# A change to a kernel

A Trainium2 kernel in Tile. Each change is traced through the code before it is run; then its result is given, and at the end why.

## The inputs

From the reference program:

~~~python
D_MODEL = 1024
BATCH = 1
SEQ = 2048
DEPTH = 1
MIX_WIDTH = D_MODEL
HG_HEADS = 4
HG_DK = 128
HG_DV = 128
HG_KEY_WIDTH = HG_HEADS * HG_DK
HG_VAL_WIDTH = HG_HEADS * HG_DV
HG_CHUNK = 64
ATT_HEADS = 8
ATT_KV_HEADS = 2
ATT_GROUP = ATT_HEADS // ATT_KV_HEADS
ATT_HD = 64
ATT_Q_WIDTH = ATT_HEADS * ATT_HD
ATT_KV_WIDTH = ATT_KV_HEADS * ATT_HD
WINDOW = 128
ATT_BLOCK = 128
HG_COLS = 2 * HG_KEY_WIDTH + 2 * HG_VAL_WIDTH
ATT_COLS = ATT_Q_WIDTH + 2 * ATT_KV_WIDTH
IN_COLS = HG_COLS + ATT_COLS
D_FF = 2816
CONV_W = 3
EPS = 1e-6
kernel_name = "hymba_hgrn2_swa_sink_convffn"
_drawn_inputs = setup_inputs
def setup_inputs(seed: int = 0) -> dict:
    key = jax.random.key(seed)
    ks = jax.random.split(key, 16)
    f32 = jnp.float32
    nrm = lambda k, shape, s: jax.random.normal(k, shape, f32) * s
    return {
        "x": jax.random.normal(ks[0], (BATCH, SEQ, D_MODEL), f32),
        "norm_mix_w": 1.0 + nrm(ks[1], (DEPTH, D_MODEL), 0.02),
        "w_in": nrm(ks[2], (DEPTH, D_MODEL, IN_COLS), D_MODEL ** -0.5),
        "b_attn": nrm(ks[3], (DEPTH, ATT_COLS), 0.02),
        "lb_logits": nrm(ks[4], (DEPTH + 1, HG_KEY_WIDTH), 0.1),
        "hg_norm_w": 1.0 + nrm(ks[5], (DEPTH, HG_DV), 0.02),
        "sinks": nrm(ks[6], (DEPTH, ATT_HEADS), 0.5),
        "w_out": nrm(ks[7], (DEPTH, MIX_WIDTH, D_MODEL), MIX_WIDTH ** -0.5),
        "norm_ffn_w": 1.0 + nrm(ks[8], (DEPTH, D_MODEL), 0.02),
        "w_gate": nrm(ks[9], (DEPTH, D_MODEL, D_FF), D_MODEL ** -0.5),
        "w_up": nrm(ks[10], (DEPTH, D_MODEL, D_FF), D_MODEL ** -0.5),
        "conv_w": nrm(ks[11], (DEPTH, CONV_W, D_FF), CONV_W ** -0.5),
        "conv_b": nrm(ks[12], (DEPTH, D_FF), 0.02),
        "w_down": nrm(ks[13], (DEPTH, D_FF, D_MODEL), D_FF ** -0.5),
        "final_norm_w": 1.0 + nrm(ks[14], (D_MODEL,), 0.02),
    }
def setup_inputs(seed=0):
    import zlib
    import numpy as np
    out = dict(_drawn_inputs(seed))
    spreads = {}
    factors = {'norm_mix_w': 2.805,
     'b_attn': 12.252,
     'hg_norm_w': 5.616,
     'sinks': 64.0,
     'norm_ffn_w': 4.266,
     'conv_b': 5.941,
     'final_norm_w': 23.56}
    for name, (base, spread) in spreads.items():
        noise = np.random.default_rng([zlib.crc32(name.encode()), seed]).standard_normal(out[name].shape)
        drawn = base * np.exp(spread * noise) if base else spread * noise
        out[name] = __import__('jax').numpy.asarray(drawn.astype(out[name].dtype))
    for name, factor in factors.items():
        out[name] = (out[name] * factor).astype(out[name].dtype)
    return out
~~~

## The kernel

This version passes the check below. Parts that the changes do not touch are left out, as marked.

~~~python
import math
from contextlib import ExitStack
import concourse.bass as bass
import concourse.tile as tile
from concourse import mybir
from concourse._compat import with_exitstack
F32 = mybir.dt.float32
F32R = mybir.dt.float32r
U32 = mybir.dt.uint32
I32 = mybir.dt.int32
AF = mybir.ActivationFunctionType
ALU = mybir.AluOpType
AX = mybir.AxisListType
PSUM = bass.MemoryType.PSUM
P = 128
D = 1024
KT = D // P
S = 2048
HALF = 1024
NH = S // HALF
TT = HALF // P
NB = HALF // 512
HG = 4
ATT_J = 4
HD = 64
FF = 2816
FT = FF // P
EPS = 1e-6
GROUPS = [4, 4, 3]
OPS = ["B11", "T1", "B21", "T2", "T3", "B22", "T4"]
QUADS = ["A11", "A12", "A21", "A22"]
PRODUCTS = [("P1", "A11", "B11"), ("P5", "S1", "T1"), ("P2", "A12", "B21"), ("P6", "S2", "T2"),
            ("P7", "S3", "T3"), ("P3", "S4", "B22"), ("P4", "A22", "T4")]
ORDER = [0, 1, 2, 3, 4, 5, 6]
LAST = [0, 3, 4, 6, 2, 1, 5]
LEVELS = [1, 2, 4, 8, 16, 32, 64]
NEG = -1.0e30
UT = 5
RAW = 3
VB = 2
@with_exitstack
def hymba_layer(ctx: ExitStack, tc: tile.TileContext, a: dict, out: bass.AP):
    nc = tc.nc
    def pool(name, bufs=1, space=None, stack=ctx, **kw):
        if space is not None:
            kw["space"] = space
        return stack.enter_context(tc.tile_pool(name=name, bufs=bufs, **kw))
    cp = pool("const")
    xp = pool("x")
    wp = pool("w")
    hp = pool("h")
    sp = pool("small", bufs=2)
# ... lines 53 to 55 left out
    atp = pool("atp", bufs=2, space=PSUM)
    spaces = {"mm": mmp, "hg": hgp, "at": atp}
    def ps(kind, name):
        return spaces[kind].tile([P, 512], F32, tag=kind, name=name)
    aux = ("hg", "at")
    def halves():
        return [(b, slice(b * 512, (b + 1) * 512)) for b in range(NB)]
    nmw = cp.tile([P, KT], F32, name="nmw")
    nc.scalar.dma_start(nmw, a["norm_mix_w"])
    ones = cp.tile([P, P], F32, name="ones")
    nc.vector.memset(ones, 1.0)
    warm = cp.tile([P, 1], F32, name="warm")
    nc.scalar.activation(warm, ones[:, 0:1], AF.Sigmoid)
    ident = cp.tile([P, P], F32, name="ident")
    nc.gpsimd.memset(ident, 1.0)
    nc.gpsimd.affine_select(out=ident, in_=ident, compare_op=ALU.is_equal, fill=0.0,
                            base=0, pattern=[[-1, P]], channel_multiplier=1)
    state = cp.tile([P, HG, P], F32, name="state")
    nc.vector.memset(state, 0.0)
    halo = cp.tile([P, FT, 2], F32, name="halo")
    nc.vector.memset(halo, 0.0)
    kc = cp.tile([P, P], F32, name="kcarry")
    vc = cp.tile([P, P], F32, name="vcarry")
    class C:
        pass
    def constants():
        C.own = cp.tile([P, P], F32, name="own")
        C.ownT = cp.tile([P, P], F32, name="ownT")
        C.prevT = cp.tile([P, P], F32, name="prevT")
        for t, op, sgn in ((C.own, ALU.is_ge, 1), (C.ownT, ALU.is_ge, -1), (C.prevT, ALU.is_gt, 1)):
            nc.gpsimd.memset(t, 1.0)
            nc.gpsimd.affine_select(out=t, in_=t, compare_op=op, fill=0.0, base=0,
                                    pattern=[[-sgn, P]], channel_multiplier=sgn)
        C.lmask = {}
        for m in LEVELS[:5]:
            t = cp.tile([P, 64], F32, name=f"lmask{m}")
            nb = 64 // m
            nc.gpsimd.memset(t, 1.0)
            nc.gpsimd.affine_select(out=t, in_=t, compare_op=ALU.is_ge, fill=0.0, base=0,
                                    pattern=[[-2 * m, nb], [0, m]], channel_multiplier=1)
            nc.gpsimd.affine_select(out=t, in_=t, compare_op=ALU.is_ge, fill=0.0, base=m - 1,
                                    pattern=[[2 * m, nb], [0, m]], channel_multiplier=-1)
            C.lmask[m] = t
        battn = C.battn = cp.tile([P, 6], F32, name="battn")
        nc.scalar.dma_start(battn, a["b_attn"])
        C.bq = cp.tile([P, ATT_J], F32, name="bq")
        nc.vector.tensor_scalar(C.bq, battn[:, 0:ATT_J], 0.125, None, op0=ALU.mult)
        C.hgw = cp.tile([P, 1], F32, name="hgw")
        nc.scalar.dma_start(C.hgw, a["hg_norm_w"])
        C.sinkb = cp.tile([P, ATT_J, 2], F32, name="sinkb")
        nc.scalar.dma_start(C.sinkb.rearrange("p j k -> p (j k)"), a["sinks"].to_broadcast([P, 8]))
        C.nfw = cp.tile([P, KT], F32, name="nfw")
        nc.scalar.dma_start(C.nfw, a["norm_ffn_w"])
        C.fnw = cp.tile([P, KT], F32, name="fnw")
        nc.scalar.dma_start(C.fnw, a["final_norm_w"])
        C.cw = cp.tile([P, FT, 4], F32, name="cw")
        nc.scalar.dma_start(C.cw, a["conv"])
        lbl = cp.tile([P, 2, HG], F32, name="lbl")
        nc.scalar.dma_start(lbl, a["lb_logits"])
        lbm = cp.tile([P, HG], F32, name="lbm")
        nc.vector.tensor_tensor(lbm, lbl[:, 0], lbl[:, 1], op=ALU.max)
        lbe = cp.tile([P, 2, HG], F32, name="lbe")
        nc.vector.tensor_tensor(lbe, lbl, lbm.unsqueeze(1).to_broadcast([P, 2, HG]), op=ALU.subtract)
        nc.scalar.activation(lbe, lbe, AF.Exp)
        nc.vector.tensor_tensor(lbm, lbe[:, 0], lbe[:, 1], op=ALU.add)
        nc.vector.reciprocal(lbm, lbm)
        C.lb = cp.tile([P, HG], F32, name="lb")
        nc.vector.tensor_tensor(C.lb, lbe[:, 0], lbm, op=ALU.mult)
        C.omlb = cp.tile([P, HG], F32, name="omlb")
        nc.vector.tensor_scalar(C.omlb, C.lb, -1.0, 1.0, op0=ALU.mult, op1=ALU.add)
    def rsqrt(ss, n, scale, keep=None):
        ms = sp.tile([P, n], F32, tag=f"ms{n}", name="ms")
        nc.vector.tensor_scalar(ms, ss, scale, EPS, op0=ALU.mult, op1=ALU.add)
        y = sp.tile([P, n], F32, tag=f"y{n}{keep}", name="y")
# ... lines 130 to 133 left out
        t = sp.tile([P, n], F32, tag=f"t{n}", name="t")
# ... lines 135 to 139 left out
    def raw4(src):
        t = wp.tile([P, D], F32, tag="raw", name="raw", bufs=RAW)
        nc.sync.dma_start(t, src)
        return t
    def prep(src, pl=None):
        raw = raw4(src)
        if pl is None:
            hi = wp.tile([P, D], F32R, tag="hi", name="whi", bufs=2)
            lo = wp.tile([P, D], F32R, tag="lo", name="wlo", bufs=2)
        else:
            hi = pl.tile([P, D], F32R, tag="wdh", name="wdh", bufs=3)
            lo = pl.tile([P, D], F32R, tag="wdl", name="wdl", bufs=3)
        nc.scalar.copy(hi, raw)
        nc.gpsimd.tensor_tensor(lo, raw, hi.bitcast(F32), op=ALU.subtract)
        return hi, lo
    def unit(src, X, name, order=range(KT), kind="mm", then={}):
        hi, lo = src if isinstance(src, tuple) else prep(src)
        o = [ps(aux[b] if kind == "aux" else kind, f"{name}{b}") for b in range(NB)]
        order = list(order)
        for i, kt in enumerate(order):
            if i in then:
                then[i]()
            wh, wl = hi[:, kt * P:(kt + 1) * P], lo[:, kt * P:(kt + 1) * P]
            xh, xl = X[kt]
            for w, x, f, l in ((wh, xh, kt == order[0], False), (wh, xl, False, False),
                               (wl, xh, False, kt == order[-1])):
                for b, bs in halves():
                    nc.tensor.matmul(o[b], w, x[:, bs], start=f, stop=l)
        return o
    def new_x():
        return (xp.tile([P, HALF], F32R, tag="xh", name="XH", bufs=KT),
                xp.tile([P, HALF], F32R, tag="xl", name="XL", bufs=KT))
    def split(src, w=None, eng=None):
        h, l = new_x()
        if w is None:
            nc.scalar.copy(h, src)
            (eng or nc.gpsimd).tensor_tensor(l, src, h.bitcast(F32), op=ALU.subtract)
        else:
            nc.scalar.activation(h, src, AF.Identity, scale=w)
            nc.vector.scalar_tensor_tensor(l, src, w, h.bitcast(F32), op0=ALU.mult, op1=ALU.subtract)
        return h, l
    class Stats:
        def __init__(self, acc, sq=None, eng=None):
            self.acc, self.sq, self.eng, self.k = acc, sq, eng or [nc.vector], 0
        def add(self, src):
            t = self.acc if self.k == 0 else self.sq() if self.sq else src
            nc.scalar.activation(t, src, AF.Square)
            if self.k:
                self.eng[self.k % len(self.eng)].tensor_tensor(self.acc, self.acc, t, op=ALU.add)
            self.k += 1
        def inverse(self, keep):
            n = self.acc.shape[-1]
            nt = n // P
            st = ps("hg", "pst")
            for c in range(nt):
                nc.tensor.matmul(st[:, c:c + 1], self.acc[:, c * P:(c + 1) * P], ones[:, 0:1],
                                 start=True, stop=True)
            rs = self.rs = rsqrt(st[:, 0:nt], nt, 1.0 / D, keep)
            dg = self.acc
            return nc.vector.tensor_tensor(dg.rearrange("p (c t) -> p c t", t=P),
                                    ident.unsqueeze(1).to_broadcast([P, nt, P]),
                                    rs.unsqueeze(2).to_broadcast([P, nt, P]), op=ALU.mult)
        def spread(self):
            n = self.acc.shape[-1]
            w = min(n, 512)
            pbs = []
            for b in range(n // w):
                pb = ps(aux[b % 2], "pinv")
                pbs.append(pb)
                nc.tensor.matmul(pb[:, 0:w], ones, self.acc[:, b * w:(b + 1) * w], start=True, stop=True)
                nc.scalar.copy(self.acc[:, b * w:(b + 1) * w], pb[:, 0:w])
            return pbs
    def inv_tile():
        return xp.tile([P, HALF], F32, tag="inv", name="invb", bufs=2)
    def slot(name):
        return hp.tile([P, HALF], F32, tag="m", name=name, bufs=KT)
    def load(hf, X, stage, W=None):
        st = Stats(inv_tile(), eng=[nc.vector, nc.gpsimd] if hf else None)
        for kt in range(KT):
            if W is not None and kt < 2:
                W.append(prep(a["w_att"][ATT_J + kt]))
            x = stage()
            nc.sync.dma_start(x, a["xT"][kt, :, hf * HALF:(hf + 1) * HALF])
            X.append(split(x, nmw[:, kt:kt + 1]))
            st.add(x)
            yield st
    def first_unit(X, W, i, then={}):
        return unit(W[i] if W else a["w_att"][ATT_J + i], X, "kv", then=then)
    def att_keys(hf, kv, invb, p):
        kT = p.tile([P, P + HALF], F32, name="kT")
        V = p.tile([P, 1 + TT, P], F32, name="V")
        if hf:
            nc.vector.tensor_copy(kT[:, 0:P], kc)
            nc.vector.tensor_copy(V[:, 0], vc)
        vT = p.tile([P, HALF], F32, tag="f", name="vT", bufs=2)
        for jj, dst in ((ATT_J, kT[:, P:]), (ATT_J + 1, vT)):
            o = kv[jj - ATT_J]
            for b, bs in halves():
                nc.vector.tensor_tensor(dst[:, bs], o[b], invb[:, bs], op=ALU.mult)
                nc.scalar.activation(dst[:, bs], dst[:, bs], AF.Identity, bias=C.battn[:, jj:jj + 1])
        for b in range(NB):
            pv = ps("at", "pv")
            for i in range(4):
                t0 = (b * 4 + i) * P
                nc.tensor.transpose(pv[:, i * P:(i + 1) * P], vT[:, t0:t0 + P], ident)
            nc.scalar.copy(V[:, 1 + 4 * b:5 + 4 * b].rearrange("p a b -> p (a b)"), pv)
        if hf + 1 < NH:
            nc.vector.tensor_copy(kc, kT[:, HALF:HALF + P])
            nc.vector.tensor_copy(vc, V[:, TT])
        return kT, V
    def attend(hf, j, X, invb, kT, V, mix, p):
        o = unit(a["w_att"][j], X, "q")
        qT = slot(f"att{j}")
        for b, bs in halves():
            nc.vector.scalar_tensor_tensor(qT[:, bs], o[b], 0.125, invb[:, bs], op0=ALU.mult, op1=ALU.mult)
            nc.scalar.activation(qT[:, bs], qT[:, bs], AF.Identity, bias=C.bq[:, j:j + 1])
        yield
        scs = []
        for g in range(NB):
            sc = p.tile([P, 2, 4, P], F32, tag="sc", name="sc", bufs=2)
            for i0 in (0, 2):
                for kv in range(2):
                    r = slice(kv * HD, (kv + 1) * HD)
                    pb = ps("at", "psc")
                    first = hf == 0 and g == 0 and i0 == 0
                    for i in range(2):
                        n = g * 4 + i0 + i
                        if first and i == 0:
                            nc.tensor.matmul(pb[:, P:2 * P], qT[r, n * P:(n + 1) * P],
                                             kT[r, (n + 1) * P:(n + 2) * P], start=True, stop=True)
                        else:
                            nc.tensor.matmul(pb[:, i * 256:(i + 1) * 256], qT[r, n * P:(n + 1) * P],
                                             kT[r, n * P:(n + 2) * P], start=True, stop=True)
                    pv = pb.rearrange("p (i w k) -> p i w k", i=2, w=2)
                    dst = sc[:, kv, i0:i0 + 2]
                    if first:
                        nc.vector.memset(dst[:, 0], NEG)
                        nc.scalar.copy(dst[:, 1], pv[:, 1, 0])
                    else:
                        nc.scalar.copy(dst, pv[:, :, 0])
                    nc.vector.copy_predicated(
                        dst, C.own.bitcast(U32).unsqueeze(1).to_broadcast([P, 2, P]), pv[:, :, 1])
            m = p.tile([P, 2, 4], F32, tag="mx", name="m", bufs=2)
            nc.vector.tensor_reduce(m.rearrange("p a b -> p (a b)"),
                                    sc.rearrange("p a b c -> p (a b) c"), axis=AX.X, op=ALU.max)
            sk = C.sinkb[:, j].unsqueeze(2).to_broadcast([P, 2, 4])
            nc.vector.tensor_tensor(m, m, sk, op=ALU.max)
            es = p.tile([P, 2, 4], F32, tag="es", name="es", bufs=2)
            nc.vector.tensor_tensor(es, sk, m, op=ALU.subtract)
            nc.vector.tensor_scalar(m, m, -1.0, None, op0=ALU.mult)
            den = p.tile([P, 2, 4], F32, tag="den", name="den", bufs=2)
            for kv in range(2):
                for i in range(4):
                    nc.scalar.activation(sc[:, kv, i], sc[:, kv, i], AF.Exp, bias=m[:, kv, i:i + 1],
                                         accum_out=den[:, kv, i:i + 1])
            nc.scalar.activation(es, es, AF.Exp)
            nc.vector.tensor_tensor(den, den, es, op=ALU.add)
            nc.vector.reciprocal(den, den)
            nc.vector.tensor_tensor(sc, sc, den.unsqueeze(3).to_broadcast([P, 2, 4, P]), op=ALU.mult)
            scs.append(sc)
        yield
        for g, sc in enumerate(scs):
            po = p.tile([P, 2, 4, P], F32, tag="pp", name="po", bufs=2)
            pp = p.tile([P, 2, 4, P], F32, tag="pp", name="pp", bufs=2)
            for kv in range(2):
                pt = ps("at", "ppt")
                for i in range(4):
                    nc.tensor.transpose(pt[:, i * P:(i + 1) * P], sc[:, kv, i], ident)
                ptv = pt.rearrange("p (i q) -> p i q", i=4)
                for dst, mk in ((po, C.ownT), (pp, C.prevT)):
                    nc.vector.tensor_tensor(dst[:, kv], ptv, mk.unsqueeze(1).to_broadcast([P, 4, P]), op=ALU.mult)
            oT = ps("at", "poT")
            for kv in range(2):
                r = slice(kv * HD, (kv + 1) * HD)
                for i in range(4):
                    n = g * 4 + i
                    noprev = hf == 0 and n == 0
                    nc.tensor.matmul(oT[r, i * P:(i + 1) * P], V[:, n + 1, r], po[:, kv, i],
                                     start=True, stop=noprev)
                    if not noprev:
                        nc.tensor.matmul(oT[r, i * P:(i + 1) * P], V[:, n, r], pp[:, kv, i],
                                         start=False, stop=True)
            gs = slice(g * 512, (g + 1) * 512)
            if j < ATT_J - 1:
                nc.scalar.copy(qT[:, gs], oT)
                mix[4 + j] = qT
            else:
                if g == 0:
                    mix[4 + j] = new_x()
                h, l = mix[4 + j]
                nc.scalar.copy(h[:, gs], oT)
                nc.vector.tensor_tensor(l[:, gs], oT, h[:, gs].bitcast(F32), op=ALU.subtract)
            yield
    def hgrn(hf, h, X, invb, vs, mix, p, fu=None):
        fu = fu or unit(a["w_f"][h], X, "f")
        f = p.tile([P, HALF], F32, tag="f", name="f", bufs=2)
        for b, bs in halves():
            nc.vector.tensor_tensor(f[:, bs], fu[b], invb[:, bs], op=ALU.mult)
            nc.scalar.activation(f[:, bs], f[:, bs], AF.Sigmoid)
        qu = unit(a["w_q"][h], X, "hq")
        q = slot(f"hg{h}")
        for b, bs in halves():
            nc.vector.scalar_tensor_tensor(q[:, bs], qu[b], 128.0 ** -0.5, invb[:, bs], op0=ALU.mult, op1=ALU.mult)
        nc.vector.tensor_scalar(f, f, C.omlb[:, h:h + 1], C.lb[:, h:h + 1], op0=ALU.mult, op1=ALU.add)
        yield
        K = p.tile([P, HALF], F32, tag="K", name="K", bufs=1)
        nc.vector.tensor_scalar(K, f, -1.0, 1.0, op0=ALU.mult, op1=ALU.add)
        Q = p.tile([P, HALF], F32, tag="Q", name="Q", bufs=1)
        nc.vector.tensor_tensor(Q, q, f, op=ALU.mult)
        ST = p.tile([P, TT, P], F32, tag="t4", name="ST", bufs=2)
        for b in range(NB):
            pd = ps("hg", "pdiag")
            for i in range(4):
                c = slice((b * 4 + i) * P, (b * 4 + i + 1) * P)
                nc.tensor.matmul(pd[:, i * P:(i + 1) * P], K[:, c], q[:, c], start=True, stop=True)
            nc.vector.tensor_tensor(ST[:, 4 * b:4 * b + 4], pd.rearrange("p (i t) -> p i t", i=4),
                                    ident.unsqueeze(1).to_broadcast([P, 4, P]), op=ALU.mult)
        def gate():
            gu = unit(a["w_g"][h], X, "g")
            s = p.tile([P, HALF], F32, tag="f", name="sg", bufs=2)
            for b, bs in halves():
                nc.vector.tensor_tensor(q[:, bs], gu[b], invb[:, bs], op=ALU.mult)
                nc.scalar.activation(s[:, bs], q[:, bs], AF.Sigmoid)
                nc.gpsimd.tensor_tensor(q[:, bs], q[:, bs], s[:, bs], op=ALU.mult)
        if h == HG - 1:
            gate()
            yield
        F = f
        for m in LEVELS:
# ... lines 369 to 372 left out
            Fv = F.rearrange("p (b w) -> p b w", w=2)
            pl = ps("hg", "plev")
            if m < 32:
                for c in range(TT):
                    nc.tensor.matmul(pl[:, c * 64:(c + 1) * 64], K[:, c * P:(c + 1) * P],
                                     Qv[:, c * nbc:(c + 1) * nbc, 1], start=True, stop=True)
            else:
                for c in range(TT):
                    for s0 in range(0, P, 2 * m):
                        nc.tensor.matmul(pl[s0:s0 + m, c * m:(c + 1) * m], K[:, c * P + s0:c * P + s0 + m],
                                         Q[:, c * P + s0 + m:c * P + s0 + 2 * m], start=True, stop=True)
            nc.vector.tensor_tensor(Qv[:, :, 1], Qv[:, :, 1], Fv[:, :, 0:1].to_broadcast([P, nb, m]), op=ALU.mult)
            nc.vector.tensor_tensor(Kv[:, :, 0], Kv[:, :, 0], Fv[:, :, 1:2].to_broadcast([P, nb, m]), op=ALU.mult)
            Fn = p.tile([P, nb], F32, tag=f"F{m}", name=f"F{m}", bufs=1)
            nc.vector.tensor_tensor(Fn, Fv[:, :, 0], Fv[:, :, 1], op=ALU.mult)
            F = Fn
            if m < 32:
                dst = ST.rearrange("p c (b w m) -> p c b w m", w=2, m=m)[:, :, :, 1]
                mk = C.lmask[m].bitcast(U32).rearrange("p (b m) -> p b m", m=m)
                nc.vector.copy_predicated(dst, mk.unsqueeze(1).to_broadcast([P, TT, nbc, m]),
                                          pl.rearrange("p (c b m) -> p c b m", c=TT, m=m))
                continue
            for s0 in range(0, P, 2 * m):
                nc.scalar.copy(ST[s0:s0 + m, :, s0 + m:s0 + 2 * m],
                               pl[s0:s0 + m, 0:TT * m].rearrange("p (c m) -> p c m", c=TT))
        yield
        v = vs[h]
        Kn = p.tile([P, TT, P], F32, tag="t4", name="Kn", bufs=2)
        for b in range(NB):
            pk = ps("hg", "pkn")
            for i in range(4):
                c = slice((b * 4 + i) * P, (b * 4 + i + 1) * P)
                nc.tensor.transpose(pk[:, i * P:(i + 1) * P], K[:, c], ident)
            nc.scalar.copy(Kn[:, 4 * b:4 * b + 4].rearrange("p a b -> p (a b)"), pk)
        SS = p.tile([P, TT, P], F32, tag="SS", name="SS", bufs=1)
        for b in range(NB):
            pu = ps("hg", "pu")
            for i in range(4):
                c = 4 * b + i
# ... lines 412 to 422 left out
        on = p.tile([P, TT, P], F32, tag="t4", name="on", bufs=2)
        ss = p.tile([P, TT], F32, tag="ss", name="ss", bufs=2)
        po = [ps("hg", "po") for _ in range(NB)]
# ... lines 426 to 437 left out
        for b, bs in halves():
            nc.vector.tensor_tensor(on[:, 4 * b:4 * b + 4], po[b].rearrange("p (i t) -> p i t", i=4),
                                    rs[:, 4 * b:4 * b + 4].unsqueeze(2).to_broadcast([P, 4, P]), op=ALU.mult)
        for b, bs in halves():
            pt = ps("hg", "pot")
# ... lines 443 to 451 left out
    def project_v(hf, pr, X, rs, p):
        v = [p.tile([P, TT, P], F32, tag="v", name="v", bufs=VB) for _ in range(2)]
        parts = [prep(a["w_v"][pr, s]) for s in range(2)]
        for tt in range(TT):
            o = ps("mm", "pvv")
            t = slice(tt * P, (tt + 1) * P)
            for kt in range(KT):
                hi, lo = parts[kt // 4]
                xh, xl = X[kt]
                c = slice((kt % 4) * 256, (kt % 4 + 1) * 256)
                nc.tensor.matmul(o[:, 0:256], xh[:, t], hi[:, c], start=kt == 0, stop=False)
                nc.tensor.matmul(o[:, 0:256], xl[:, t], hi[:, c], start=False, stop=False)
                nc.tensor.matmul(o[:, 0:256], xh[:, t], lo[:, c], start=False, stop=kt == KT - 1)
            for i in range(2):
                nc.scalar.activation(v[i][:, tt], o[:, i * P:(i + 1) * P], AF.Identity, scale=rs[:, tt:tt + 1])
        return v
    def split_into(h, l, src, eng=None):
        nc.scalar.copy(h, src)
        (eng or nc.gpsimd).tensor_tensor(l, src, h.bitcast(F32), op=ALU.subtract)
    class Operands:
        def __init__(self, p):
            self.p, self.t = p, {}
        def get(self, op, i):
            if (op, i // 2) not in self.t:
                if op in ("B11", "T1", "B21"):
                    pl, tags, n = self.p, ("xh2", "xl2"), 6
                else:
                    pl, tags, n = xp, ("xh", "xl"), KT
                self.t[op, i // 2] = [pl.tile([P, 2, 512], F32R, tag=t, name=op, bufs=n) for t in tags]
            h, l = self.t[op, i // 2]
            return h[:, i % 2], l[:, i % 2]
    def out_proj(hf, M, p):
        order = [0, 4, 1, 5, 2, 6, 7, 3]
        lo, hi = slice(0, 512), slice(512, HALF)
        acc = inv_tile()
        st = Stats(acc)
        sts = [Stats(acc[:, bs], lambda: p.tile([P, 512], F32, tag="ut", name="sq", bufs=UT)) for _, bs in halves()]
# ... lines 489 to 491 left out
        for d in range(KT):
            x = p.tile([P, HALF], F32, tag="ga", name="xres", bufs=2)
# ... lines 494 to 499 left out
            k = dp.tile([P, HALF], F32, name=f"keep{hf}{d}")
# ... lines 501 to 504 left out
            if d < 4:
                split_into(*ops.get("B11", d), t[:, lo])
                t1 = p.tile([P, 512], F32, tag="ut", name="t1", bufs=UT)
# ... lines 508 to 521 left out
    def prep_pair(src1, src2):
        r1, r2 = raw4(src1), raw4(src2)
        lo, hi = slice(0, 512), slice(512, D)
        def ring():
            return (wp.tile([P, D], F32R, tag="hi", name="whi", bufs=2),
                    wp.tile([P, D], F32R, tag="lo", name="wlo", bufs=2))
        def m(name, shape, dt=F32R):
            return hp.tile(shape, dt, tag="m", name=name, bufs=KT)
        A = ring()
        split_into(*A, r1)
        S = m("S", [P, D], F32)
        nc.vector.tensor_tensor(S[:, lo], r2[:, lo], r2[:, hi], op=ALU.add)
        nc.vector.tensor_tensor(S[:, hi], S[:, lo], r1[:, lo], op=ALU.subtract)
        B = m("Sh", [P, D]), m("Sl", [P, D])
# ... lines 536 to 538 left out
        R = ring()
# ... lines 540 to 545 left out
    def pair_unit(W, ops, p, evac):
        kinds = iter(("mm", "hg", "mm", "at") * 2)
        def prod(w, t):
            wh, wl = W[w]
            o = ps(next(kinds), w)
            for i in range(4):
                xh, xl = ops.get(t, i)
                ws = slice(i * P, (i + 1) * P)
                nc.tensor.matmul(o, wh[:, ws], xh, start=i == 0, stop=False)
                nc.tensor.matmul(o, wh[:, ws], xl, start=False, stop=False)
                nc.tensor.matmul(o, wl[:, ws], xh, start=False, stop=i == 3)
            return o
        def tmp(name):
            return p.tile([P, 512], F32, tag="ut", name=name, bufs=UT)
        s1, s5, u2, u3 = tmp("s1"), tmp("s5"), tmp("u2"), tmp("u3")
# ... lines 561 to 567 left out
        nc.vector.tensor_tensor(u2, o, s1, op=ALU.add)
# ... lines 569 to 577 left out
    def gate_up(hf, ops, hs, p):
        acts = {(g, op): dp.tile([P, n, 512], F32, name=f"act{hf}{g}{op}") for g, n in enumerate(GROUPS) for op in OPS}
        lo, hi = slice(0, 512), slice(512, HALF)
        invb = hs.acc
        srcs = [w[2 * pr:2 * pr + 2] for pr in range(FT // 2) for w in (a["w_gate"], a["w_up"])]
        nxt = prep_pair(srcs[0][0], srcs[0][1])
        for pr in range(FT // 2):
            f0 = 2 * pr
            W, nxt = nxt, None
            ga = [p.tile([P, 2 + HALF], F32, tag="ga", name="ga", bufs=2) for _ in range(2)]
            def gate(i, j, x, y, _):
                dst = ga[i][:, 2 + j * 512:2 + (j + 1) * 512]
                iv = invb[:, j * 512:(j + 1) * 512]
                if y is not None:
                    nc.vector.tensor_tensor(dst, x, y, op=ALU.add)
                    x = dst
                nc.gpsimd.tensor_tensor(dst, x, iv, op=ALU.mult)
# ... lines 595 to 614 left out
            def up(i, j, x, y, t):
                dst = ys[i][:, j * 512:(j + 1) * 512]
                if y is not None:
                    t = t if t is not None else p.tile([P, 512], F32, tag="ut", name="c11", bufs=UT)
                    nc.vector.tensor_tensor(t, x, y, op=ALU.add)
                    x = t
                nc.vector.tensor_tensor(dst, x, dst, op=ALU.mult)
            W = nxt
# ... lines 623 to 625 left out
            def keep(pr=pr, y1=ys[0], y2=ys[1]):
                g = max(k for k in range(len(GROUPS)) if sum(GROUPS[:k]) <= pr)
                dst = {op: acts[g, op][:, pr - sum(GROUPS[:g])] for op in OPS}
                tt = slot("T13")
                nc.sync.dma_start(dst["B11"], y1[:, lo])
                nc.sync.dma_start(dst["B21"], y2[:, lo])
                nc.sync.dma_start(dst["B22"], y2[:, hi])
                nc.gpsimd.tensor_tensor(tt[:, lo], y1[:, hi], y1[:, lo], op=ALU.subtract)
                nc.sync.dma_start(dst["T1"], tt[:, lo])
                nc.vector.tensor_tensor(tt[:, hi], y2[:, hi], y1[:, hi], op=ALU.subtract)
                nc.sync.dma_start(dst["T3"], tt[:, hi])
                nc.vector.tensor_tensor(y1[:, lo], tt[:, hi], y1[:, lo], op=ALU.add)
                nc.sync.dma_start(dst["T2"], y1[:, lo])
                nc.vector.tensor_tensor(y2[:, lo], y2[:, lo], y1[:, lo], op=ALU.subtract)
                nc.sync.dma_start(dst["T4"], y2[:, lo])
# ... lines 641 to 643 left out
    def down(hf, kept, acts, keep, p):
        lo, hi = slice(0, 512), slice(512, HALF)
# ... lines 646 to 648 left out
        def lower(l, src, h):
            turn[0] += 1
            eng = nc.vector if turn[0] % 3 == 0 else nc.gpsimd
            eng.tensor_tensor(l, src, h.bitcast(F32), op=ALU.subtract)
        def both(shape, name, own):
            pl, tags, n = (xp, ("xh", "xl"), KT) if own else (wp, ("hi", "lo"), 2)
            return [pl.tile(shape, F32R, tag=t, name=name + t, bufs=n) for t in tags]
        def act_op(g, op):
            G, r = GROUPS[g], []
            for i in range(0, G, 2):
                n = min(2, G - i)
                raw = wp.tile([P, n, 512], F32, tag="raw", name="raw", bufs=RAW)
                nc.sync.dma_start(raw, acts[g, op][:, i:i + n])
                h, l = both([P, n, 512], "act", True)
                nc.scalar.copy(h, raw)
                lower(l, raw, h)
                r += [(h[:, k], l[:, k]) for k in range(n)]
            return r
        quads = {}
        def w_op(g, op):
            n = 2 * GROUPS[g] * P
            def q(name):
                if (g, name) not in quads:
                    quads[g, name] = [p.tile([P, n], F32, tag=t, name="wr", bufs=6) for t in ("xh2", "xl2")]
                    if name[0] == "A":
                        for b in range(2):
                            nc.sync.dma_start(quads[g, name][b], a[f"w_down{g}"][QUADS.index(name), b])
                return quads[g, name]
            src, r = [], []
            for b in range(2):
                if op in ("S1", "S2") and (g, "S1") not in quads:
                    for i in range(2):
                        nc.vector.tensor_tensor(q("S1")[i], q("A21")[i], q("A22")[i], op=ALU.add)
                if op == "S1":
                    t = q("S1")[b]
                elif op == "S2":
                    if g + 1 < len(GROUPS):
                        quads[g, "S2"] = q("S1")
                    t = q("S2")[b]
                    nc.vector.tensor_tensor(t, q("S1")[b], q("A11")[b], op=ALU.subtract)
                elif op == "S3":
                    t = q("A21")[b]
                    nc.vector.tensor_tensor(t, q("A11")[b], t, op=ALU.subtract)
                elif op == "S4":
                    t = q("A12")[b]
                    nc.vector.tensor_tensor(t, t, q("S2")[b], op=ALU.subtract)
                else:
                    t = q(op)[b]
                h, l = both([P, n], "wd", b == 0)
                nc.scalar.copy(h, t)
                lower(l, t, h)
                r.append((h, l))
            return r
        def prep_product(k):
            g, _, w, t = todo[k]
            return act_op(g, t), w_op(g, w)
        hh = []
        def load_h():
            for d in range(len(hh), len(hh) + 4):
                t = slot(f"h{d}")
                nc.sync.dma_start(t, kept[d])
                hh.append(t)
        def done(st, d, bs):
            t = hh[d][:, bs]
            st.add(t)
            nc.scalar.activation(t, t, AF.Identity, scale=C.fnw[:, d:d + 1])
        def add(t, o, eng=nc.vector):
            eng.tensor_tensor(t, t, o, op=ALU.add)
        def partial():
            return [p.tile([P, 512], F32, tag="ut", name="u", bufs=UT) for _ in range(4)]
        X = []
        nxt = prep_product(0)
        u = partial()
        acc = inv_tile()
        s1, s2 = [Stats(acc[:, bs], lambda: p.tile([P, 512], F32, tag="ga", name="fsq", bufs=2)) for bs in (lo, hi)]
        keep()
        load_h()
        for k, (g, name, _, _) in enumerate(todo):
            last = g == len(GROUPS) - 1
            (A, W), nxt = nxt, None
            if k + 1 < len(todo):
                nxt = prep_product(k + 1)
                if k == 0:
                    load_h()
            if k + 2 == len(todo) and not final:
                stage = iter(("xh2", "xl2") * (KT // 2))
                for xs in load(hf + 1, X, lambda: p.tile([P, HALF], F32, tag=next(stage), name="x", bufs=6)):
                    pass
            G = GROUPS[g]
            if name == "P1" and g:
                u = partial()
            for d in range(4):
                o = ps("mm" if k % 2 == 0 else aux[d % 2], "pdn")
                wh, wl = W[d // 2]
                for i, (ah, al) in enumerate(A):
                    c = slice((d % 2 * G + i) * P, (d % 2 * G + i + 1) * P)
                    nc.tensor.matmul(o, wh[:, c], ah, start=i == 0, stop=False)
                    nc.tensor.matmul(o, wh[:, c], al, start=False, stop=False)
                    nc.tensor.matmul(o, wl[:, c], ah, start=False, stop=i == G - 1)
                h1, h2 = hh[d], hh[d + 4]
                if name == "P1":
                    nc.scalar.copy(u[d], o)
                    add(h1[:, lo], o)
                elif name == "P5":
                    add(h1[:, hi], o)
                    add(h2[:, hi], o)
                    if last:
                        done(s2, d + 4, hi)
                elif name == "P2":
                    add(h1[:, lo], o)
                    if last:
                        done(s1, d, lo)
                elif name == "P6":
                    add(u[d], o)
                    add(h1[:, hi], u[d], nc.gpsimd)
                elif name == "P7":
                    add(u[d], o)
                    add(h2[:, lo], u[d], nc.gpsimd)
                    add(h2[:, hi], u[d], nc.gpsimd)
                elif name == "P3":
                    add(h1[:, hi], o)
                    if last:
                        done(s2, d, hi)
                elif name == "P4":
                    add(h2[:, lo], o)
                    if last:
                        done(s1, d + 4, lo)
                if final and last and name == "P5":
                    if d == 1:
                        s1.inverse("o")
                    elif d == 3:
                        pbs = s1.spread()
        if final:
            with tc.issue_after(s2.inverse("o").ins):
                finish(hf, hh, pbs, s1, lo)
            finish(hf, hh, s2.spread(), s2, hi)
            return None
        both_halves = Stats(acc)
        kv = [first_unit(X, None, 0, {5: lambda: both_halves.inverse("o")})]
        kv.append(first_unit(X, None, 1, {2: lambda: finish(hf, hh, both_halves.spread(), both_halves, slice(0, HALF)),
                                          6: lambda: xs.inverse("x")}))
        f0 = unit(a["w_f"][0], X, "f", kind="aux", then={4: xs.spread})
        return X, kv, xs.acc, xs.rs, f0
    def finish(hf, hh, pbs, st, bs):
        for d in (1, 0, 2, 4, 3, 5, 7, 6):
            t = hh[d][:, bs]
            if d % 3 == 1:
                nc.gpsimd.tensor_tensor(t, t, st.acc, op=ALU.mult)
            else:
                nc.vector.tensor_tensor(t, t, pbs[0] if len(pbs) == 1 else st.acc, op=ALU.mult)
            eng = nc.scalar if hf + 1 == NH and d % 2 else nc.sync
            eng.dma_start(out[d, :, hf * HALF + bs.start:hf * HALF + bs.stop], t)
    X, W = [], []
    for xs in load(0, X, lambda: slot("x"), W):
        pass
    kv = [first_unit(X, W, i) for i in range(2)]
    constants()
    xs.inverse("x")
    f0 = unit(a["w_f"][0], X, "f", kind="aux", then={4: xs.spread})
    nxt = X, kv, xs.acc, xs.rs, f0
    for hf in range(NH):
        X, kv, invb, rs, f0 = nxt
        with ExitStack() as st:
            p = pool(f"mix{hf}", stack=st, reuse_waits="tile")
            kT, V = att_keys(hf, kv, invb, p)
            mix = [None] * KT
            vs = []
            M = {}
            for h in range(HG):
                hg = hgrn(hf, h, X, invb, vs, mix, p, f0 if h == 0 else None)
                at = attend(hf, h, X, invb, kT, V, mix, p)
                next(hg)
                if h == HG - 1:
                    next(at)
                    next(hg)
                    for kt in (0, 4, 1, 5, 2, 6):
                        M[kt] = split(mix[kt])
                    next(hg)
                else:
                    next(hg)
                    next(at)
                if h % 2 == 0:
                    vs += project_v(hf, h // 2, X, rs, p)
                next(at)
                next(hg)
                if h < HG - 1:
                    next(hg)
                next(at)
                if h < HG - 1:
                    next(at)
                    next(hg)
                else:
                    next(hg)
                    next(at)
            M[7], M[3] = mix[7], mix[3]
        with ExitStack() as st:
            p = pool(f"ffn{hf}", stack=st, reuse_waits="tile")
# ... lines 846 to 848 left out
def _layout(i):
    import numpy as np
    def cols(w, idx):
        t = w[:, idx].reshape(KT, P, len(idx))
        return t.transpose(1, 0, 2).reshape(P, -1)
# ... lines 854 to 856 left out
    att0 = 2048
    att = [np.concatenate([att0 + j * HD + ar(HD), att0 + (j + 4) * HD + ar(HD)]) for j in range(4)]
    att += [att0 + 512 + ar(P), att0 + 640 + ar(P)]
    b = i["b_attn"][0]
    rows = [ar(P) + h * P for h in range(4)]
    rows += [512 + np.concatenate([j * HD + ar(HD), (j + 4) * HD + ar(HD)]) for j in range(4)]
    w_out = i["w_out"][0][np.concatenate(rows)]
    w_v = np.stack([cols(w_in, 1024 + pr * 256 + ar(256)).reshape(P, 2, D).transpose(1, 0, 2) for pr in range(2)])
    conv = np.concatenate([i["conv_w"][0], i["conv_b"]], 0)
    d = {
# ... lines 867 to 870 left out
        "w_v": w_v,
        "w_g": np.stack([cols(w_in, 1536 + h * P + ar(P)) for h in range(4)]),
        "w_att": np.stack([cols(w_in, c) for c in att]),
        "b_attn": np.stack([b[c - att0] for c in att], 1),
        "lb_logits": i["lb_logits"].reshape(2, HG, P).transpose(2, 0, 1),
        "hg_norm_w": i["hg_norm_w"].reshape(P, 1),
        "sinks": i["sinks"].reshape(2, 4).T.reshape(1, 8),
# ... lines 878 to 890 left out
def kernel(**inputs):
# ... lines 892 to 896 left out
    aps = {k[3:]: nc.dram_tensor(k, v.shape, mybir.dt.from_np(v.dtype), kind="ExternalInput").ap()
           for k, v in arrays.items()}
    out = nc.dram_tensor("out", (KT, P, S), F32, kind="ExternalOutput").ap()
# ... lines 900 to 904 left out
~~~

## The check

Each version is built for the chip and then run in the instruction-level simulator with its race detector on. The run must end, and the outputs must be finite and agree with the reference within bounds. A version can fail by a data race, a semaphore race, a deadlock, NaN or inf, wrong values, a read of memory that it has not written, or a refusal by the build. The simulator fills memory that was never written with NaN and refuses most reads of bytes that still belong to an earlier tile. Tile gives a tile its slot at its first write; tiles of one tag take their slots in the order in which the code first writes them, while other ready work may be reordered; a deadlock over slots is found when the kernel is built.

## Change 1, to the kernel above

~~~diff
--- before.py
+++ after.py
@@ -74,7 +74,7 @@
     nc.vector.memset(state, 0.0)
     halo = cp.tile([P, FT, 2], F32, name="halo")
     nc.vector.memset(halo, 0.0)
-    kc = cp.tile([P, P], F32, name="kcarry")
+    kc = cp.tile([P, 2, P], F32R, name="kcarry")
     vc = cp.tile([P, P], F32, name="vcarry")
     class C:
         pass
@@ -210,7 +210,7 @@
                 nc.scalar.copy(self.acc[:, b * w:(b + 1) * w], pb[:, 0:w])
             return pbs
     def inv_tile():
-        return xp.tile([P, HALF], F32, tag="inv", name="invb", bufs=2)
+        return xp.tile([P, HALF], F32, tag="inv", name="invb", bufs=1)
     def slot(name):
         return hp.tile([P, HALF], F32, tag="m", name=name, bufs=KT)
     def load(hf, X, stage, W=None):
@@ -225,18 +225,24 @@
             yield st
     def first_unit(X, W, i, then={}):
         return unit(W[i] if W else a["w_att"][ATT_J + i], X, "kv", then=then)
+    def rows(kv):
+        return slice(kv * HD, (kv + 1) * HD)
     def att_keys(hf, kv, invb, p):
-        kT = p.tile([P, P + HALF], F32, name="kT")
+        KS = p.tile([P, 2, P + HALF], F32R, name="KS")
         V = p.tile([P, 1 + TT, P], F32, name="V")
         if hf:
-            nc.vector.tensor_copy(kT[:, 0:P], kc)
+            nc.vector.tensor_copy(KS[:, :, 0:P], kc)
             nc.vector.tensor_copy(V[:, 0], vc)
-        vT = p.tile([P, HALF], F32, tag="f", name="vT", bufs=2)
-        for jj, dst in ((ATT_J, kT[:, P:]), (ATT_J + 1, vT)):
+        kT, vT = [p.tile([P, HALF], F32, tag="f", name=n, bufs=2) for n in ("kT", "vT")]
+        for jj, dst in ((ATT_J, kT), (ATT_J + 1, vT)):
             o = kv[jj - ATT_J]
             for b, bs in halves():
                 nc.vector.tensor_tensor(dst[:, bs], o[b], invb[:, bs], op=ALU.mult)
                 nc.scalar.activation(dst[:, bs], dst[:, bs], AF.Identity, bias=C.battn[:, jj:jj + 1])
+        for kv in range(2):
+            r, other = rows(kv), rows(1 - kv)
+            nc.scalar.copy(KS[r, kv, P:], kT[r])
+            nc.vector.tensor_tensor(KS[other, kv, P:], kT[r], KS[r, kv, P:].bitcast(F32), op=ALU.subtract)
         for b in range(NB):
             pv = ps("at", "pv")
             for i in range(4):
@@ -244,10 +250,10 @@
                 nc.tensor.transpose(pv[:, i * P:(i + 1) * P], vT[:, t0:t0 + P], ident)
             nc.scalar.copy(V[:, 1 + 4 * b:5 + 4 * b].rearrange("p a b -> p (a b)"), pv)
         if hf + 1 < NH:
-            nc.vector.tensor_copy(kc, kT[:, HALF:HALF + P])
+            nc.vector.tensor_copy(kc, KS[:, :, HALF:HALF + P])
             nc.vector.tensor_copy(vc, V[:, TT])
-        return kT, V
-    def attend(hf, j, X, invb, kT, V, mix, p):
+        return KS, V
+    def attend(hf, j, X, invb, KS, V, mix, p):
         o = unit(a["w_att"][j], X, "q")
         qT = slot(f"att{j}")
         for b, bs in halves():
@@ -257,19 +263,27 @@
         scs = []
         for g in range(NB):
             sc = p.tile([P, 2, 4, P], F32, tag="sc", name="sc", bufs=2)
+            gs = slice(g * 512, (g + 1) * 512)
+            qh = wp.tile([P, 2, 512], F32R, tag="raw", name="qh", bufs=RAW)
+            ql = p.tile([P, 512], F32R, tag="pp", name="ql", bufs=4)
+            for kv in range(2):
+                r, other = rows(kv), rows(1 - kv)
+                nc.scalar.copy(qh[r, kv], qT[r, gs])
+                nc.scalar.copy(qh[other, kv], qT[r, gs])
+                nc.gpsimd.tensor_tensor(ql[r], qT[r, gs], qh[r, kv].bitcast(F32), op=ALU.subtract)
             for i0 in (0, 2):
                 for kv in range(2):
-                    r = slice(kv * HD, (kv + 1) * HD)
+                    r = rows(kv)
                     pb = ps("at", "psc")
                     first = hf == 0 and g == 0 and i0 == 0
                     for i in range(2):
                         n = g * 4 + i0 + i
-                        if first and i == 0:
-                            nc.tensor.matmul(pb[:, P:2 * P], qT[r, n * P:(n + 1) * P],
-                                             kT[r, (n + 1) * P:(n + 2) * P], start=True, stop=True)
-                        else:
-                            nc.tensor.matmul(pb[:, i * 256:(i + 1) * 256], qT[r, n * P:(n + 1) * P],
-                                             kT[r, n * P:(n + 2) * P], start=True, stop=True)
+                        w0 = 1 if first and i == 0 else 0
+                        o = pb[:, i * 256 + w0 * P:(i + 1) * 256]
+                        ks = slice((n + w0) * P, (n + 2) * P)
+                        nc.tensor.matmul(o, qh[:, kv, (i0 + i) * P:(i0 + i + 1) * P], KS[:, kv, ks],
+                                         start=True, stop=False)
+                        nc.tensor.matmul(o, ql[r, (i0 + i) * P:(i0 + i + 1) * P], KS[r, kv, ks], start=False, stop=True)
                     pv = pb.rearrange("p (i w k) -> p i w k", i=2, w=2)
                     dst = sc[:, kv, i0:i0 + 2]
                     if first:
@@ -299,25 +313,26 @@
             scs.append(sc)
         yield
         for g, sc in enumerate(scs):
-            po = p.tile([P, 2, 4, P], F32, tag="pp", name="po", bufs=2)
-            pp = p.tile([P, 2, 4, P], F32, tag="pp", name="pp", bufs=2)
+            pm = []
             for kv in range(2):
+                pm.append([p.tile([P, 4, P], F32, tag="pp", name=n, bufs=4) for n in ("po", "pp")])
                 pt = ps("at", "ppt")
                 for i in range(4):
                     nc.tensor.transpose(pt[:, i * P:(i + 1) * P], sc[:, kv, i], ident)
                 ptv = pt.rearrange("p (i q) -> p i q", i=4)
-                for dst, mk in ((po, C.ownT), (pp, C.prevT)):
-                    nc.vector.tensor_tensor(dst[:, kv], ptv, mk.unsqueeze(1).to_broadcast([P, 4, P]), op=ALU.mult)
+                for dst, mk in zip(pm[kv], (C.ownT, C.prevT)):
+                    nc.vector.tensor_tensor(dst, ptv, mk.unsqueeze(1).to_broadcast([P, 4, P]), op=ALU.mult)
             oT = ps("at", "poT")
             for kv in range(2):
-                r = slice(kv * HD, (kv + 1) * HD)
+                r = rows(kv)
+                po, pp = pm[kv]
                 for i in range(4):
                     n = g * 4 + i
                     noprev = hf == 0 and n == 0
-                    nc.tensor.matmul(oT[r, i * P:(i + 1) * P], V[:, n + 1, r], po[:, kv, i],
+                    nc.tensor.matmul(oT[r, i * P:(i + 1) * P], V[:, n + 1, r], po[:, i],
                                      start=True, stop=noprev)
                     if not noprev:
-                        nc.tensor.matmul(oT[r, i * P:(i + 1) * P], V[:, n, r], pp[:, kv, i],
+                        nc.tensor.matmul(oT[r, i * P:(i + 1) * P], V[:, n, r], pp[:, i],
                                          start=False, stop=True)
             gs = slice(g * 512, (g + 1) * 512)
             if j < ATT_J - 1:
@@ -330,7 +345,7 @@
                 nc.scalar.copy(h[:, gs], oT)
                 nc.vector.tensor_tensor(l[:, gs], oT, h[:, gs].bitcast(F32), op=ALU.subtract)
             yield
-    def hgrn(hf, h, X, invb, vs, mix, p, fu=None):
+    def hgrn(hf, h, X, invb, vs, WG, mix, p, fu=None):
         fu = fu or unit(a["w_f"][h], X, "f")
         f = p.tile([P, HALF], F32, tag="f", name="f", bufs=2)
         for b, bs in halves():
@@ -355,7 +370,7 @@
             nc.vector.tensor_tensor(ST[:, 4 * b:4 * b + 4], pd.rearrange("p (i t) -> p i t", i=4),
                                     ident.unsqueeze(1).to_broadcast([P, 4, P]), op=ALU.mult)
         def gate():
-            gu = unit(a["w_g"][h], X, "g")
+            gu = unit(WG.get(h, a["w_g"][h]), X, "g")
             s = p.tile([P, HALF], F32, tag="f", name="sg", bufs=2)
             for b, bs in halves():
                 nc.vector.tensor_tensor(q[:, bs], gu[b], invb[:, bs], op=ALU.mult)
@@ -719,8 +734,8 @@
         X = []
         nxt = prep_product(0)
         u = partial()
-        acc = inv_tile()
-        s1, s2 = [Stats(acc[:, bs], lambda: p.tile([P, 512], F32, tag="ga", name="fsq", bufs=2)) for bs in (lo, hi)]
+        acc = s1 = s2 = None
+        sums = lambda: [Stats(acc[:, bs], lambda: p.tile([P, 512], F32, tag="ga", name="fsq", bufs=2)) for bs in (lo, hi)]
         keep()
         load_h()
         for k, (g, name, _, _) in enumerate(todo):
@@ -735,6 +750,9 @@
                 for xs in load(hf + 1, X, lambda: p.tile([P, HALF], F32, tag=next(stage), name="x", bufs=6)):
                     pass
             G = GROUPS[g]
+            if name == "P4" and last:
+                acc = wp.tile([P, HALF], F32, tag="raw", name="sums", bufs=RAW)
+                s1, s2 = sums()
             if name == "P1" and g:
                 u = partial()
             for d in range(4):
@@ -810,13 +828,13 @@
         X, kv, invb, rs, f0 = nxt
         with ExitStack() as st:
             p = pool(f"mix{hf}", stack=st, reuse_waits="tile")
-            kT, V = att_keys(hf, kv, invb, p)
+            KS, V = att_keys(hf, kv, invb, p)
             mix = [None] * KT
             vs = []
-            M = {}
+            M, WG = {}, {}
             for h in range(HG):
-                hg = hgrn(hf, h, X, invb, vs, mix, p, f0 if h == 0 else None)
-                at = attend(hf, h, X, invb, kT, V, mix, p)
+                hg = hgrn(hf, h, X, invb, vs, WG, mix, p, f0 if h == 0 else None)
+                at = attend(hf, h, X, invb, KS, V, mix, p)
                 next(hg)
                 if h == HG - 1:
                     next(at)
@@ -829,6 +847,8 @@
                     next(at)
                 if h % 2 == 0:
                     vs += project_v(hf, h // 2, X, rs, p)
+                if h < HG - 1:
+                    WG[h] = prep(a["w_g"][h])
                 next(at)
                 next(hg)
                 if h < HG - 1:
~~~

### Trace

1. The hunks in order.
- `kc` becomes `[P, 2, P]` F32R, 1024 B per partition instead of 512.
- `inv_tile` goes from `bufs=2` to `bufs=1`, tag "inv" in `xp`.
- `rows(kv)` is new. `att_keys` builds `KS` `[P, 2, P + HALF]` F32R instead of a lasting `kT`; `kT` and `vT` now share tag "f", `bufs=2`.
- `kc` is saved from `KS`.
- In `attend`, `qh` takes tag "raw" and `ql` takes tag "pp"; each score block is two F32R matmuls instead of one F32 matmul.
- `po` and `pp` become four `[P, 4, P]` tiles, tag "pp", `bufs=4`.
- `hgrn` receives `WG`; `gate` uses `WG.get(h, a["w_g"][h])`.
- In `down`, `acc` becomes a "raw" tile made at the last group's P4.
- The main loop calls `WG[h] = prep(a["w_g"][h])` for h < 3.

2. `KS` writers. For kv=0, r is partitions 0-63 and other is 64-127. `nc.scalar.copy(KS[r, kv, P:], kT[r])` puts the rounded key on 0-63; `nc.vector.tensor_tensor(KS[other, kv, P:], kT[r], KS[r, kv, P:]...)` puts the remainder on 64-127. For kv=1 the halves swap. Columns 128 to 1151 are therefore written on all partitions for both kv. The two vector inputs start in the same quadrant, so the hang the Trainium skill describes for two SBUF inputs starting in different quadrants does not arise; only the output is shifted by 64. The loop reuses the name `kv`, but `o = kv[jj - ATT_J]` is finished with by then.

3. Is `KS[:, :, 0:P]` read unwritten at hf=0? The only block that would reach it is n=0. There `first` holds and i=0, so w0=1, `ks = slice(128, 256)` and `o = pb[:, 128:256]`. For n=1, `ks` is 128:384. For n=7, it is 896:1152, the last column of 1152. At hf=1 the columns come from `kc`, saved at hf=0 from `KS[:, :, 1024:1152]`, the last key block. `first` does not depend on kv, so kv=1 is covered too. The unwritten strip `pb[:, 0:128]` is not read: that branch reads `pv[:, 1, 0]` and `pv[:, :, 1]`.

4. Score arithmetic. `qh[:, kv]` holds rounded q of head rows r on both halves, so the 128-row matmul gives qh·Kh + qh·Kl. The second, `ql[r]` with `KS[r, kv, ks]`, adds ql·Kh. Only ql·Kl is dropped, as in `unit`. `ql` has both partition halves written before its use, one per kv. All four operands are F32R produced by F32R writes, and each pair begins on the same partition.

5. PSUM bits. Can i=1's `start=True` clear the bits between i=0's two matmuls, since the second waits for `ql` from gpsimd? They write one tile `pb`, and two TensorE instructions on one bank keep queue order. The Trainium skill states that matmuls start and complete in program order and that a first matmul clears bits, not data. So i=0's group is closed when i=1 begins. The 64-row matmul uses a subset of the rows of the preceding 128-row one; the collision that the skill reports is between different row tiles of one tiling mode, and one bank here sees only one 64-row position. A bank has one kv, which settles that.

6. Tag "f" and tag "pp". `kT` and `vT` are live together: two slots of two. `kT` is last read by the `KS` lines, `vT` by the transposes, all written earlier than hgrn's `f`. For "pp", section three holds po/pp for kv=0 and kv=1, four of four; the next g waits on oT matmuls that come earlier in code. `ql` appears in section two, when the previous attend is complete in code. No later tile is needed to free an earlier one.

7. Tag "raw" in mixing, three slots of 4096 B. `qh` is 2·512·4 = 4096 B. Its readers are the g-loop's own matmuls and subtraction. Nothing takes "raw" between a `qh` write and its last read, so a slot always frees.

8. Tags "hi"/"lo", two slots. `project_v` holds both until tt=7. `WG[h]` is written after it and holds one until `gate`. The printed code between (scores, `Kn`) calls no `prep`; gate's place for h < 3 is in left-out lines of hgrn, but at worst one slot is still free for any single unit. For h=3 the dictionary lacks the key and `unit` preps the AP itself.

9. "inv" with one slot. Users in order: load(0), out_proj of half 0, load(1), out_proj of half 1. out_proj's sum writes come after all mixing readers of `invb`. `gate_up` reads `hs.acc`; load(1) writes next, inside `down` after `gate_up`. With `down`'s own inv tile gone, two inv tiles are never needed at once: `finish` uses the raw tile while `xs.acc` holds "inv".

10. `down`'s `acc`. LAST = [0, 3, 4, 6, 2, 1, 5] gives P1, P6, P7, P4, P2, P5, P3 (the line building `todo` is left out; the printed `s1.inverse` at P5 requires P4 and P2 earlier, which agrees). The first `done` is therefore in P4, `done(s1, d + 4, lo)`, after `s1, s2 = sums()`. `last` is set at the loop top. `s2` starts at P5, writing `acc[:, hi]`.

11. Does the long-lived `acc` choke "raw"? At P4, P2's two raws precede it in code. Their readers do not depend on `acc`. After it come P5's two, P3's two, then preps for two kv units and f0, all with two free slots; each raw's release needs only its own split. `acc` itself is released by `finish` in the second kv unit, whose matmuls need that unit's weight but not a third raw slot. Slots come from a free pool, so a live `acc` does not block the other two.

12. Space while mixing, in bytes.
- const about 8384.
- x: 32768·2 + 4096 = 69632.
- w: 12288 + 16384 = 28672.
- h: 32768.
- small: about 576.
- mix: KS 9216, V 4608, f 8192, sc 8192, mx/es/den 192, pp 8192, K and Q 8192, t4 8192, F levels 4064, SS 4096, ss 64, v 8192, in all 71392.

The total is 211424 against about 208 KiB. The change adds 4608 + 512 − 4096 = 1024, leaving about 1,400 B. Tiles in left-out lines of hgrn or rsqrt could eat into that; the printed tiles fit.

13. Weighing. No printed access reads unwritten bytes, no ring needs a later tile, and the operands are legal. The riskiest new access is `acc` living in the "raw" ring, closed by the two remaining slots sufficing for every later prep. The remaining doubts are the thin space margin and the 64-row F32R matmul accumulating after a 128-row one. The forecast is a pass.

Verdict before the run: it passes the check (chance of passing: 79 in 100).

### Result

The version passed the check.

## Why change 1 passed

A near version deadlocked:

~~~text
DeadlockException: Deadlock detected!
Tile whi_715 (needed by I-717, InstTensorCopy from kernel.py::152) is waiting for a slot of tag 'hi' of pool 'w' (bufs=2); all of that tag's slots are held by whi_533, whi_709.
Tile pvv_827 (needed by I-828, InstMatmult from kernel.py::478) is waiting for a slot of tag 'mm' of pool 'mm' (bufs=4); all of that tag's slots are held by pvv_719, pvv_746, pvv_773, pvv_800.
Tile raw_1405 (needed by I-1406, InstDMACopy from kernel.py::142) is waiting for a slot of tag 'raw' (without tag= or offset=, a tile's tag is its name) of pool 'w' (bufs=3); all of that tag's slots are held by raw_1267, raw_1328, raw_713.
[cut]
~~~

From that version to this one:

~~~diff
--- before.py
+++ after.py
@@ -346,5 +346,5 @@
                 nc.vector.tensor_tensor(l[:, gs], oT, h[:, gs].bitcast(F32), op=ALU.subtract)
             yield
-    def hgrn(hf, h, X, invb, vs, mix, p, fu=None):
+    def hgrn(hf, h, X, invb, vs, WG, mix, p, fu=None):
         fu = fu or unit(a["w_f"][h], X, "f")
         f = p.tile([P, HALF], F32, tag="f", name="f", bufs=2)
@@ -370,7 +370,6 @@
             nc.vector.tensor_tensor(ST[:, 4 * b:4 * b + 4], pd.rearrange("p (i t) -> p i t", i=4),
                                     ident.unsqueeze(1).to_broadcast([P, 4, P]), op=ALU.mult)
-        wg = prep(a["w_g"][h]) if h < HG - 1 else a["w_g"][h]
         def gate():
-            gu = unit(wg, X, "g")
+            gu = unit(WG.get(h, a["w_g"][h]), X, "g")
             s = p.tile([P, HALF], F32, tag="f", name="sg", bufs=2)
             for b, bs in halves():
@@ -833,7 +832,7 @@
             mix = [None] * KT
             vs = []
-            M = {}
+            M, WG = {}, {}
             for h in range(HG):
-                hg = hgrn(hf, h, X, invb, vs, mix, p, f0 if h == 0 else None)
+                hg = hgrn(hf, h, X, invb, vs, WG, mix, p, f0 if h == 0 else None)
                 at = attend(hf, h, X, invb, KS, V, mix, p)
                 next(hg)
@@ -849,4 +848,6 @@
                 if h % 2 == 0:
                     vs += project_v(hf, h // 2, X, rs, p)
+                if h < HG - 1:
+                    WG[h] = prep(a["w_g"][h])
                 next(at)
                 next(hg)
~~~

The place most easily broken is the two-slot "hi"/"lo" ring around `project_v`. Its line `parts = [prep(a["w_v"][pr, s]) for s in range(2)]` needs both slots together, because each `tt` runs through all eight `kt` with `parts[kt // 4]`.

The near version ran `wg = prep(a["w_g"][h])` inside `hgrn`, before the level loop. The main loop reaches that before `project_v`, while the reader, `gate()`, comes later for h < 3 (its call there is left out). The gate weight thus held one slot across `project_v`.

The message fits: `whi_715` waits while `whi_533` and `whi_709` hold "hi". They are likely the second `w_v` half, the gate weight and the first `w_v` half. Four `pvv` tiles fill "mm" and the fifth, `pvv_827`, waits. The gate's own outputs use "mm" too, and are written after the `pvv` tiles, so `whi_533` cannot be released. The "raw" wait likely follows from it.

In this version `WG[h] = prep(a["w_g"][h])` stands after `project_v`. The weight waits for `w_v` slots that project_v's own matmuls free, and nothing printed between it and `gate()` calls `prep`.

The deciding rule, from the check: tiles of one tag get slots in code order of first write.

The trace in hindsight. Step 8 decided it: "`project_v` holds both until tt=7. `WG[h]` is written after it" is the ordering that the near version lacked. Step 13 put the main risk on `acc` in the "raw" ring instead, though that ring was sound.

Recounted: mixing 71392 bytes, total 211424 against about 212,800, margin about 1,400, growth 1024.

Steps 8, 9, 10 and 12 rested partly on left-out lines: the gate call for h < 3, parts of `out_proj`, the line building `todo`, unseen tiles. The pass settles the thin space margin and the accumulation of the 64-row matmul after the 128-row one in the checker; a chip was not run.

To carry over. When a weight's prefetch is moved ahead of its use, list every tile of the same tag first written in between, and check that none of them needs all the slots at once for work that the use has to wait for, as `project_v` needs both here.
